# One step of a hybrid layer: FFN, LRU-pool mixer, cross-attention, FFN

A Trainium2 kernel in Tile, and a series of changes to it. Each change is traced through the code, then its result is given.

The kernel takes 512 prompt and 64 sample columns through a first FFN, a mixer of LRU and pooling branches, cross-attention to a memory, and a second FFN. TensorE takes each split operand as a rounded float32r part and a remainder and sums three products in PSUM. Weight panels arrive by DMA in the six `wr` slots and are split by ScalarE and VectorE into four `wh` and four `wl` slots. In the query loop each `query(p)` forms two of the eight query chunks from seven block products over `nx`, writes prompt columns to `qq` and sample columns to `z`, and the following query multiplies `z` with cached keys into `sps`. Order comes from tracked reads and writes, from slot reuse, and from manual edges that `mm` adds while `"ff"` is open or `pinned` is set.

## The inputs

The reference program's inputs, by name, type and shape:

~~~text
x_prompt: float32 [1, 512, 1024]
x_sample: float32 [8, 8, 1024]
mem_prompt: float32 [1, 256, 1024]
state_conv: float32 [1, 8, 3, 512]
state_lru: float32 [1, 8, 512]
state_pool: float32 [1, 8, 15, 512]
cache_mem_k: float32 [1, 8, 256, 4, 256]
cache_mem_v: float32 [1, 8, 256, 4, 256]
ffn1_norm: float32 [1, 1024]
ffn1_w_gate: float32 [1, 1024, 2816]
ffn1_w_up: float32 [1, 1024, 2816]
ffn1_w_down: float32 [1, 2816, 1024]
mix_norm: float32 [1, 1024]
w_in: float32 [1, 1024, 1536]
conv_w: float32 [1, 4, 512]
conv_b: float32 [1, 512]
lru_wa: float32 [1, 8, 64, 64]
lru_ba: float32 [1, 512]
lru_wx: float32 [1, 8, 64, 64]
lru_bx: float32 [1, 512]
lru_lambda: float32 [1, 512]
pool_w: float32 [1, 4, 128, 128]
pool_scale: float32 [1, 512]
w_out: float32 [1, 1024, 1024]
xattn_norm: float32 [1, 1024]
mem_norm: float32 [1, 1024]
xattn_wq: float32 [1, 1024, 1024]
xattn_wk: float32 [1, 1024, 1024]
xattn_wv: float32 [1, 1024, 1024]
xattn_wo: float32 [1, 1024, 1024]
ffn2_norm: float32 [1, 1024]
ffn2_w_gate: float32 [1, 1024, 2816]
ffn2_w_up: float32 [1, 1024, 2816]
ffn2_w_down: float32 [1, 2816, 1024]
final_norm: float32 [1024]
~~~

## The kernel

This version passes the check below. Parts that the changes do not touch are left out, as marked.

~~~python
from collections import deque
from contextlib import ExitStack
import concourse.bass as bass
import concourse.tile as tile
from concourse import mybir
from concourse.masks import make_identity
from concourse._compat import with_exitstack
F32 = mybir.dt.float32
F32R = mybir.dt.float32r
AF = mybir.ActivationFunctionType
ALU = mybir.AluOpType
AX = mybir.AxisListType
PSUM = bass.MemoryType.PSUM
P = 128
DC = 8
TP, TS = 512, 64
T = TP + TS
HT = T // 2
FFC = 22
STD = (3, 2)
FAST = 4
PLAIN = (16, 2), (18, 4)
NQ = DC // 2
TAIL = ((0, 320), (320, T))
WARM = 6
WRB, WSB = 6, 4
KP = DC // 2
N11, N12, N21, N22, T1, T2, T3 = range(7)
T4 = N12
LC = 4
NB, ST = 8, 8
CW = 4
CS = TP + CW - 1
CE = CS + NB * (ST + CW - 1)
CN = CE - (CW - 1)
LB, PB = 12, 4
PW = 15
PS = TP + PW
PE_ = PS + NB * (ST + PW)
WINS = (2, 4, 8, 16)
ML = 256
XH, HD = 4, 256
EPS = 1e-6
NEG = {"g1": 0, "g2": 1, "gx": 0}
_C = {}
_n = 0
for _name, _w in (
    ("g1", 8), ("gm", 8), ("gx", 8), ("g2", 8), ("gf", 8), ("gk", 8),
    ("cw", 16), ("cb", 4), ("ba", 4), ("bx", 4), ("lam", 4), ("ps", 4), ("ic", 15),
):
    _C[_name] = _n
    _n += _w
NCONST = _n
NSTATE = LC * NB * 3 + LC * NB + LC * NB * PW
O_PC, O_SC = 0, 12
O_PL, O_SL = 108, 112
O_PP, O_SP = 144, 204
NSMALL = 684
@with_exitstack
def hybrid_step(ctx, tc, a):
    nc = tc.nc
    v, s, te = nc.vector, nc.scalar, nc.tensor
    const = ctx.enter_context(tc.tile_pool(name="const", bufs=1))
    wp = ctx.enter_context(tc.tile_pool(name="wp", bufs=WSB))
    rows = ctx.enter_context(tc.tile_pool(name="rows", bufs=2))
    now, ends = {}, {}
    def begin(name, **kw):
        cm = tc.tile_pool(name=name, reuse_waits="tile", **{"bufs": 1, **kw})
        now[name] = cm.__enter__()
        ends[name] = cm
        return now[name]
    def end(*names):
        for name in names:
            ends.pop(name).__exit__(None, None, None)
            now.pop(name)
    def f(ap):
        return ap.bitcast(F32)
    def halves(ap):
        return ap.rearrange("p (h n) -> p h n", h=2)
    def bank(name):
        return now["ps"].tile([P, 2, 512], F32, tag="ps", bufs=4, name=name)
    cst = const.tile([P, NCONST], F32, name="cst")
    nc.scalar.dma_start(cst, a["consts"])
    def col(name, i=0):
        c = _C[name] + i
        return cst[:, c:c + 1]
    x = const.tile([P, DC, T], F32, name="x")
    pair_ = const.tile([P, 2], F32, name="ones")
# ... lines 89 to 91 left out
    ident = const.tile([P, P], F32, name="ident")
    make_identity(nc, ident)
    mean = const.tile([P, P], F32R, name="mean")
    v.tensor_scalar(mean, ident, 0.0, 1.0 / (DC * P), op0=ALU.mult, op1=ALU.add)
    neg = const.tile([P, 2, DC], F32, name="neg")
    def negate(*names):
        for name in names:
            v.tensor_scalar(neg[:, NEG[name], :], cst[:, _C[name]:_C[name] + DC], -1.0, None, op0=ALU.mult)
    negate("g1", "g2")
    def ncol(name, i=0):
        return neg[:, NEG[name], i:i + 1]
    s.activation(rows.tile([P, T], F32, tag="acc", bufs=1, name="table")[:, :1], ones, AF.Sqrt)
    begin("ff", space=PSUM)
    chain, latest, pinned = [None], [None], [False]
    def after_(i, j):
        tc.add_manual_dep(i.ins, j.ins.name, mybir.DependencyInfo(
            mybir.DependencyClass.NoSync, mybir.DependencyReason.DATA), reason="order")
    def mm(*args, **kw):
        i = te.matmul(*args, **kw)
        latest[0] = i.ins
        if "ff" in now or pinned[0]:
            if chain[0] is not None:
                tc.add_manual_dep(i.ins, chain[0].name, mybir.DependencyInfo(
                    mybir.DependencyClass.NoSync, mybir.DependencyReason.DATA), reason="order")
            chain[0] = i.ins
        return i
    warm = now["ff"].tile([P, 512], F32, tag="u", bufs=2, name="warm")
    for _ in range(WARM):
        mm(warm[:, :P], lhsT=ident, rhs=ident, start=True, stop=True)
    scratch = ctx.enter_context(tc.tile_pool(name="scratch", bufs=1, space=bass.MemoryType.DRAM))
    dsum = [scratch.tile([NQ, P, 2, 2 * P], F32, name=f"dsum{i}") for i in range(FAST)]
# ... lines 123 to 127 left out
    def background(n=1):
        for _ in range(min(n, len(jobs) + len(added))):
            go_ = []
            if len(added) > 1 or not jobs:
                out, more = added.popleft()
                go_.append(nc.gpsimd.dma_start(out, more, accum_op=ALU.add))
            if jobs:
                out, first, more = jobs.popleft()
                go_.append(nc.gpsimd.dma_start(out, first))
                added.append((out, more))
            for i in go_:
                tc.add_manual_dep(i.ins, latest[0].name, mybir.DependencyInfo(
                    mybir.DependencyClass.Sync, mybir.DependencyReason.DATA), reason="pace")
    cast, first = [None], [None]
    def split(hi, lo, src, scale=None):
        if scale is None:
            i = cast[0] = s.copy(hi, src)
            if first[0] is not None:
                after_(i, first[0])
            return v.tensor_tensor(out=lo, in0=src, in1=f(hi), op=ALU.subtract)
        s.activation(hi, src, AF.Copy, scale=scale)
        return v.scalar_tensor_tensor(out=lo, in0=src, scalar=scale, in1=f(hi), op0=ALU.mult, op1=ALU.subtract)
    def panel(dram, n, m, name, behind=None, load_behind=None):
        raw = wp.tile([P, n, m], F32, tag="wr", bufs=WRB, name=f"wr_{name}")
        i = nc.sync.dma_start(raw, dram)
        if load_behind is not None:
            after_(i, load_behind)
        hi = wp.tile([P, n, m], F32R, tag="wh", name=f"wh_{name}")
        lo = wp.tile([P, n, m], F32R, tag="wl", name=f"wl_{name}")
        i = split(hi, lo, raw)
        if behind is not None:
            after_(i, behind)
        return hi, lo
    def mm3(out, w, xx, first, last):
        (wh, wl), (xh, xl) = w, xx
        steps = ((wh, xh), (wh, xl), (wl, xh))
        for i, (lhs, rhs) in enumerate(steps):
            for o, r in zip(out, rhs):
                mm(o, lhsT=lhs, rhs=r, start=first and i == 0, stop=last and i == 2)
    def outs(ps, n=HT):
        return [ps[:, h, :n] for h in range(2)]
    def project(ps, w, xx, order=range(DC), hs=(0, 1), first=True, last=True):
        order = list(order)
        for i, k in enumerate(order):
            mm3([ps[:, h, :HT] for h in hs], (w[0][:, k, :], w[1][:, k, :]),
                [[t[:, k, h * HT:(h + 1) * HT] for h in hs] for t in xx],
                first and i == 0, last and i == len(order) - 1)
    def operand(name, pool):
        return [pool.tile([P, DC, T], F32R, tag="A", bufs=2, name=f"{name}{i}") for i in "hl"]
    class Norm:
        def __init__(self, gain, name, pool):
            self.gain, self.name = gain, name
            self.xx = operand(name, pool)
            self.acc = rows.tile([P, T], F32, tag="acc", bufs=1, name=f"acc_{name}")
        def split(self, j):
            split(self.xx[0][:, j, :], self.xx[1][:, j, :], x[:, j, :], col(self.gain, j))
        def add(self, j):
            self.split(j)
            square_sum(self.acc, j)
        def start(self, ps):
            self.q = row_factor([self.acc], self.name, ps[:, 1, :])
        def rstd(self):
            return spread(self.q, self.name)
        def rstd_wide(self):
            return row_factor_wide(self.acc, self.name)
    def square_sum(acc, j, c0=0, c1=T):
        if j == 0:
            s.activation(acc[:, c0:c1], x[:, j, c0:c1], AF.Square)
        else:
            sq = rows.tile([P, T], F32, tag="sq", name="sq")[:, :c1 - c0]
            s.activation(sq, x[:, j, c0:c1], AF.Square)
            v.tensor_add(acc[:, c0:c1], acc[:, c0:c1], sq)
    def blocks(n, parts=2):
        h = n // parts
        return [i * h + o for i in range(parts) for o in sorted({*range(0, h - P + 1, P), h - P})]
    def row_factor(accs, name, ps, n=T, parts=2):
# ... lines 204 to 206 left out
        u, y, q = (rows.tile([P, 8], F32, tag=f"rf{i}", bufs=1, name=f"rf{i}_{name}")[:, :k] for i in range(3))
        for i, o in enumerate(offs):
            for j, part in enumerate(accs):
                mm(ps[:, i:i + 1], lhsT=part[:, o:o + P], rhs=ones, start=j == 0, stop=j == len(accs) - 1)
        s.activation(y, ps, AF.Sqrt, bias=eps)
        v.tensor_scalar(u, ps, EPS, None, op0=ALU.add)
        rsqrt(q, u, y)
        return q
    def rsqrt(q, u, y):
        v.reciprocal(q, y)
        v.scalar_tensor_tensor(out=y, in0=u, scalar=-0.5, in1=q, op0=ALU.mult, op1=ALU.mult)
        v.tensor_mul(y, y, q)
        return v.scalar_tensor_tensor(out=q, in0=y, scalar=1.5, in1=q, op0=ALU.add, op1=ALU.mult)
    def row_factor_wide(acc, name, n=T):
        h = n // 2
        ps = bank(f"mw_{name}")
        r = rows.tile([P, n], F32, tag=f"rstd{n}", bufs=1, name=f"rstd_{name}")
        parts_ = [rows.tile([P, T], F32R, tag="sq", name=f"acc{q}_{name}")[:, :n] for q in "hl"]
# ... lines 225 to 228 left out
        u, y = (rows.tile([P, T], F32, tag="sq", name=f"{q}_{name}")[:, :n] for q in ("var", "t"))
# ... lines 230 to 237 left out
    def spread(q, name, n=T):
# ... lines 239 to 243 left out
        r = rows.tile([P, n], F32, tag=f"rstd{n}", bufs=1, name=f"rstd_{name}")
        s.copy(halves(r), pr[:, :, :h])
        return r
    class HalfNorm(Norm):
        def __init__(self, gain, name, pool, acc=True, tiles=None):
            self.gain, self.name = gain, name
            self.xx = tiles or [[pool.tile([P, 2, 7, HT], F32R, tag="S", bufs=4, name=f"{name}{q}{i}") for i in range(2)]
                       for q in "hl"]
            self.acc = rows.tile([P, T], F32, tag="acc", bufs=1, name=f"acc_{name}") if acc else None
        def part(self, q, p, b):
            return self.xx[q][p // 2][:, p % 2, b, :]
        def split(self, j):
            b = N11 + 2 * (j % 2)
            hi, lo = (q[j // 4][:, j // 2 % 2, b:b + 2, :] for q in self.xx)
            split(hi, lo, halves(x[:, j, :]), ncol(self.gain, j))
        def sums(self, p, t):
# ... lines 260 to 263 left out
            b = halves(rows.tile([P, T], F32, tag="sq", name=f"b_{self.name}{p}"))
# ... lines 265 to 272 left out
        def last(self, i, t):
            self.last_sum(i, t)
            self.last_split(i, t)
        def last_split(self, i, t):
            hi, lo = (q[i] for q in self.xx)
            split(hi[:, :, T4, :], lo[:, :, T4, :], t)
# ... lines 279 to 285 left out
    def product(out, w, n, b, start):
        for k in range(KP):
            for i, (qw, qx) in enumerate(((0, 0), (0, 1), (1, 0))):
                mm(out, lhsT=w(qw, k), rhs=n.part(qx, k, b), start=start and k == 0 and i == 0,
                   stop=k == KP - 1 and i == 2, skip_group_check=True)
    def ffn(name, n, fp, turn, plain, head=False):
        wstd, wgu, wq, wd = (a[f"{name}_{q}"] for q in ("s", "gu", "d", "dp"))
        def single(tag, nm_):
            return now["ff"].tile([P, 512], F32, tag=tag, bufs={"u": 2, "d": 4}.get(tag, 1), name=nm_)
        def small_tile(nm_):
            return fp.tile([P, HT], F32, tag="pc", bufs=2, name=nm_)
        def full_tile(nm_):
            return fp.tile([P, T], F32, tag="e", bufs=3, name=nm_)
        def raw_tile(nm_):
            return wp.tile([P, 2, KP, P], F32, tag="wr", bufs=WRB, name=nm_)
        def std(ps, w, ks):
            for k in ks:
                mm3(ps, (w[0][:, k, :], w[1][:, k, :]),
                    [[n.part(q, k // 2, N11 + 2 * (k % 2) + h) for h in range(2)] for q in range(2)],
                    k == 0, k == DC - 1)
        def accumulators(i):
            if (plain - i) % 2:
                return [[single("d", f"{q}{h}") for h in range(2)] for q in ("pg", "pu")]
            return [single("u", f"pg{h}") for h in range(2)], [single(tag, f"pu{tag}") for tag in "ca"]
        def pieces(ps, sb):
            return [(q[:, :HT], sb[:, h * HT:(h + 1) * HT]) for h, q in enumerate(ps)]
        def cols(ps):
            return [q[:, :HT] for q in ps]
# ... lines 314 to 324 left out
        def parts_of(src, nm_):
            w = [wp.tile([P, 2, KP, P], F32R, tag=tag, name=f"{tag}_{nm_}") for tag in ("wh", "wl")]
            split(*w, src)
            if out_[0] is not None and nm_ == "e":
                after_(cast[0], out_[0])
            return [lambda q, k, i=i: w[q][:, i, k, :] for i in range(2)]
        def load_11(f, behind=None):
            if f < FFC:
                raws[f] = [raw_tile("r0")]
                i = nc.sync.dma_start(raws[f][0], wgu[f - plain, :, 0:2])
                if behind is not None:
                    after_(i, behind)
# ... lines 337 to 349 left out
        def load_22(f):
            if f < FFC:
                raw22[f] = wp.tile([P, KP, P], F32, tag="wr", bufs=WRB, name="r22")
                nc.sync.dma_start(raw22[f], wgu[f - plain, :, 3])
        def prepare_e(f):
            if f < FFC:
                W[f] = {}
                W[f]["E"], W[f]["11"] = parts_of(raws[f][0], "e")
# ... lines 358 to 363 left out
        def prepare_h(f):
            if f < FFC:
                W[f]["12"], W[f]["H"] = parts_of(raws.pop(f)[1], "h")
        def prepare_22(f):
            w = [wp.tile([P, KP, P], F32R, tag=tag, name=f"{tag}_22") for tag in ("wh", "wl")]
            split(*w, raw22.pop(f))
            W[f]["22"] = lambda q, k: w[q][:, k, :]
# ... lines 371 to 373 left out
        def fetch(i):
            if i < len(panels) and i not in fetched:
# ... lines 376 to 378 left out
                fetched[i] = wp.tile([P, fg, P], F32, tag="wr", bufs=WRB, name=f"wr_d{j}")
                nc.sync.dma_start(fetched[i], wd[j, :, c0:c0 + fg, :])
        def make(i, pool=None):
            if i < len(panels) and i not in wdown:
                fetch(i)
                gi, j = panels[i]
                if pool is None:
                    w = [fp.tile([P, PLAIN[gi][1], P], F32R, tag=tag, bufs=3, name=f"{tag}{j}") for tag in ("dh", "dl")]
                else:
                    w = [pool.tile([P, PLAIN[gi][1], P], F32R, name=f"t{q}{j}") for q in "hl"]
                split(*w, fetched[i])
                wdown[i] = w
        def down(gi, after=None):
            c0, fg = PLAIN[gi]
            pd = {}
            def step(j, k):
# ... lines 395 to 406 left out
                elif k == fg - 1:
                    add = rows.tile([P, T], F32, tag="sq", name="add")
# ... lines 409 to 412 left out
        def go(m):
            for _ in range(min(m, len(steps))):
                some = steps.popleft()
                for q, *at in some if isinstance(some, list) else [some]:
                    q(*at)
        def hidden(f):
            b = 2 * (f % 2)
            return [q[:, b:b + 2, :].rearrange("p h n -> p (h n)") for q in pairs[f // 2]]
        raw, raw22, pairs, t2 = {}, {}, {}, {}
        def pair(p):
            pairs[p] = [fp.tile([P, 7, HT], F32R, tag=tag, bufs=3, name=f"{tag}{p}") for tag in ("ph", "pl")]
# ... lines 424 to 441 left out
        def build_plain(f):
            if f // 2 not in pairs:
                pair(f // 2)
            split(*hidden(f), raw[f])
        draw, dparts, made, taken = {}, {}, [0], [None]
        td = fp.tile([P, 4, 2, P], F32, name="td")
        def slot(i, k):
            return td[:, (i + k) % 4]
        def fetch_pair(i, half):
            if i < FAST * NQ:
# ... lines 452 to 458 left out
                if half == 0:
                    t = draw[i] = fp.tile([P, 2, P], F32, tag="t2", bufs=2, name=f"t2{i}")
                    nc.sync.dma_start(t, wq[g, q, :, 3 * head])
        def ensure(n):
            while made[0] < min(n, 4 * FAST * NQ):
                i, k = divmod(made[0], 4)
                w = [fp.tile([P, 2, 2, P], F32R, tag=tag, bufs=3, name=f"{tag}{i}{k}") for tag in ("dh", "dl")]
# ... lines 466 to 487 left out
        def quick(g):
# ... lines 489 to 495 left out
            def take(dst, src, sign):
                taken[0] = s.activation(dst, src, AF.Copy, scale=0.5 * sign)
            def s11(i):
                ensure(4 * i + 2)
                ps[i] = cols([single("d", q) for q in ("dU", "dC", "dA", "dD")])
                U, C, A, D = ps[i]
                put(i, "11", N11, U, True)
                s.copy(A, U)
            def sE(i):
                U, C, A, D = ps[i]
                put(i, "E", T1, C, True)
                t = halves(rows.tile([P, T], F32, tag="acc", bufs=1, name="add_e"))
# ... lines 508 to 511 left out
            def sF(i):
                ensure(4 * i + 3)
                U, C, A, D = ps[i]
                put(i, "F", T2, U, False)
                s.copy(D, U)
            def s12(i):
                U, C, A, D = ps[i]
                put(i, "12", N21, A, False)
                ps[i, 1] = rows.tile([P, T], F32, tag="sq", name="add_1")
                take(ps[i, 1][:, :HT], A, -1)
            def sH(i):
                ensure(4 * i + 4)
                U, C, A, D = ps[i]
                put(i, "H", T3, U, False)
                ps[i, 2] = rows.tile([P, T], F32, tag="sq", name="add_2")
                take(ps[i, 2][:, HT:], U, 1)
            def sG(i):
                ensure(4 * i + 5)
                U, C, A, D = ps[i]
# ... lines 531 to 534 left out
            def s22(i):
                U, C, A, D = ps[i]
# ... lines 537 to 542 left out
        if head:
            xs = [fp.tile([P, DC * P], F32, tag=tag, bufs=3, name=f"xs_{tag}{i}") for i in range(2) for tag in ("ph", "pl")]
        ts = [fp.tile([P, 2, 3, HT], F32, tag=tag, bufs=3, name=f"t_{tag}") for tag in ("ph", "pl")]
        ps0, ps1 = accumulators(0), accumulators(1)
        if head:
            ws = [[wp.tile([P, DC, P], dt, tag=tag, bufs=bufs, name=f"{tag}_0{i}")
# ... lines 549 to 572 left out
        if head:
            u, y, q = (rows.tile([P, 8], F32, tag=f"rf{i}", bufs=1, name=f"rf{i}_{n.name}")[:, :5] for i in range(3))
            ms = rows.tile([P, T], F32, tag="acc", bufs=1, name=f"ms_{n.name}")[:, :5]
# ... lines 576 to 602 left out
        r = rows.tile([P, T], F32, tag=f"rstd{T}", bufs=1, name=f"rstd_{n.name}")
# ... lines 604 to 635 left out
        def fill():
            go(1)
        def finish_chunk(c):
            w, U, g = c
            product(U, w["22"], n, T4, False)
            v.tensor_mul(g[:, :HT], U, g[:, :HT])
# ... lines 642 to 651 left out
        for f in range(plain, FFC):
            w = W[f]
            U, C, A = (single(tag, f"p{tag}")[:, :HT] for tag in "uca")
# ... lines 655 to 737 left out
        i = s.activation(rows.tile([P, T], F32, tag="acc", bufs=1, name="table")[:, :1], ones, AF.Sqrt)
        after_(i, cast[0])
        ws = [wdown[gi * DC + j] for j in range(DC)]
        acc = rows.tile([P, T], F32, tag="acc", bufs=1, name="acc_f")
        pds = {}
        def factors(c0, c1, q):
            pr = single("d", "rs")[:, :c1 - c0]
            for i, o in enumerate(blocks(c1 - c0, 1)):
                mm(pr[:, o:o + P], lhsT=q[:, i:i + 1].to_broadcast([P, P]), rhs=ident, start=True, stop=True)
            return pr
        def finish(engine, queue, c0, c1, j0, j1, rr):
            y = x[:, j0:j1, c0:c1]
            engine.tensor_tensor(out=y, in0=y, in1=rr.unsqueeze(1).to_broadcast([P, j1 - j0, c1 - c0]), op=ALU.mult)
            queue.dma_start(a["o_y"][:, j0:j1, c0:c1], y)
        for c0, c1 in TAIL:
            late = []
            for j in range(DC):
# ... lines 755 to 770 left out
                else:
                    sq = rows.tile([P, T], F32, tag="sq", name="sq")[:, :c1 - c0]
# ... lines 773 to 781 left out
                if c0 and j == 4:
                    pr = factors(0, c0, q)
                    rb = tp.tile([P, c0], F32, name="rb")
# ... lines 785 to 793 left out
        rb = tp.tile([P, c1 - c0], F32, name="rb_1")
# ... lines 795 to 800 left out
    def to_mixer():
        nonlocal nm
        end("s1")
        nm = Norm("gm", "nm", begin("r1", side="right"))
        return nm.add
# ... lines 806 to 811 left out
    if True:
        small = mp.tile([P, NSMALL], F32, name="small")
        yy = operand("y", now["r2"])
        st = mp.tile([P, NSTATE], F32, name="st")
# ... lines 816 to 819 left out
        gwh = mp.tile([P, 3 * LC, P], F32R, name="gwh")
        gwl = mp.tile([P, 3 * LC, P], F32R, name="gwl")
        for c0, c1 in ((0, 2 * LC), (2 * LC, 3 * LC)):
            gw = wp.tile([P, c1 - c0, P], F32, tag="wr", bufs=WRB, name="gw")
            nc.sync.dma_start(gw, a["gw"][:, c0:c1, :])
            split(gwh[:, c0:c1, :], gwl[:, c0:c1, :], gw)
        def tiny(name):
            return mp.tile([P, LC], F32, name=name)
# ... lines 828 to 852 left out
        def seqs(buf, start, step, off, n):
            q = buf[:, start:start + NB * step].rearrange("p (b k) -> p b k", k=step)
            return q[:, :, off:off + n]
        def small_view(o, c, n, m=None):
            if m is None:
                return small[:, o + c * n:o + (c + 1) * n]
            return small[:, o + c * n * m:o + (c + 1) * n * m].rearrange("p (b k) -> p b k", k=m)
        def ltemp(name, dt=F32, **kw):
            return mp.tile([P, CN], dt, tag="l", bufs=LB, name=name, **kw)
        def ptemp(n, name, dt=F32):
            return mp.tile([P, n], dt, tag="p", bufs=PB, name=name)
# ... lines 864 to 866 left out
        def proj(kind, c):
            base = {"l": 0, "g": LC, "p": 2 * LC}[kind]
            ps[kind, c] = bank(f"in_{kind}{c}")
            project(ps[kind, c], panel(a["w_in"][base + c], DC, P, "i"), nm.xx)
            background()
        def lru_in(c):
            u = mp.tile([P, CE], F32, tag="u", bufs=2, name=f"u{c}")
# ... lines 874 to 889 left out
        CH = CN // 2
        def lru_gates(c):
            uc, *ux = ucs[c]
            ri[c] = []
            for k, bias in ((0, "ba"), (LC, "bx")):
                pg = bank(f"pg{c}_{k}")
                mm3(outs(pg, CH), (gwh[:, k + c, :], gwl[:, k + c, :]),
                    [[q[:, h * CH:(h + 1) * CH] for h in range(2)] for q in ux], True, True)
                g = ltemp(f"ri{k}_{c}")
                s.activation(halves(g), pg[:, :, :CH], AF.Sigmoid, bias=col(bias, c))
                ri[c].append(g)
            v.tensor_mul(ri[c][1], ri[c][1], uc)
        def lru_scan(cs):
            for c in cs:
                aa = ltemp(f"aa{c}")
                m = mp.tile([P, CN], F32, tag="u", bufs=2, name=f"m{c}")
# ... lines 906 to 910 left out
                v.tensor_scalar(rg, rg, -1.0, 0.0, op0=ALU.mult, op1=ALU.max)
                v.memset(seqs(aa, TP, ST + CW - 1, CW - 2, 1), 0.0)
                aas[c] = aa
            for c in cs:
                m, h = ri[c]
                roots.append(s.activation(m, m, AF.Sqrt))
                v.tensor_mul(m, m, h)
                v.tensor_copy(seqs(m, TP, ST + CW - 1, CW - 2, 1), st_lru[:, c, :].unsqueeze(2))
                v.tensor_tensor_scan(h, aas[c], m, 0.0, op0=ALU.mult, op1=ALU.add)
                g_.tensor_copy(small_view(O_PL, c, 1), h[:, TP - 1:TP])
                g_.tensor_copy(small_view(O_SL, c, NB, 1), seqs(h, TP, ST + CW - 1, ST + CW - 2, 1))
                hs[c] = h
        def pool_in(c):
            e = ptemp(PE_, f"pe{c}")
            g_.memset(e[:, 0:PW], 0.0)
            g_.tensor_copy(seqs(e, PS, ST + PW, 0, PW), st_pool[:, c])
            evict(e, PW, ST + PW, PW, ps["p", c])
            g_.tensor_copy(small_view(O_PP, c, PW), e[:, TP:TP + PW])
            g_.tensor_copy(small_view(O_SP, c, NB, PW), seqs(e, PS, ST + PW, ST, PW))
            es[c] = e
        def pool_delta(c):
# ... lines 932 to 939 left out
            d = rows.tile([P, T], F32, tag="sq", name=f"pd{c}")
            v.scalar_tensor_tensor(out=d[:, :TP], in0=cur[:, PW:PS], scalar=1.0 / win, in1=e[:, PW:PS],
                                   op0=ALU.mult, op1=ALU.subtract)
            v.scalar_tensor_tensor(out=d[:, TP:].rearrange("p (b k) -> p b k", k=ST),
                                   in0=seqs(cur, PS, ST + PW, PW, ST), scalar=1.0 / win,
                                   in1=seqs(e, PS, ST + PW, PW, ST), op0=ALU.mult, op1=ALU.subtract)
            t = mp.tile([P, PW], F32, tag="pt", name=f"pt{c}")
            v.tensor_mul(t[:, :win - 1], cur[:, PW:PW + win - 1], cst[:, _C["ic"]:_C["ic"] + win - 1])
            v.tensor_sub(d[:, :win - 1], t[:, :win - 1], e[:, PW:PW + win - 1])
            split(*es[c], d)
        def pool_out(c):
            po = bank(f"po{c}")
            mm3(outs(po), (gwh[:, 2 * LC + c, :], gwl[:, 2 * LC + c, :]),
                [[q[:, h * HT:(h + 1) * HT] for h in range(2)] for q in es[c]], True, True)
            split(halves(yy[0][:, LC + c, :]), halves(yy[1][:, LC + c, :]), po[:, :, :HT], col("ps", c))
        def gate_in(c):
            gs[c] = ltemp(f"g{c}")[:, :T]
            return v.tensor_mul(halves(gs[c]), ps["g", c][:, :, :HT], halves(r))
        def gate_out(c):
            g = gs[c]
            v.tensor_mul(g[:, :TP], g[:, :TP], hs[c][:, :TP])
            q = g[:, TP:].rearrange("p (b k) -> p b k", k=ST)
            v.tensor_mul(q, q, seqs(hs[c], TP, ST + CW - 1, CW - 1, ST))
            split(yy[0][:, c, :], yy[1][:, c, :], g)
        proj("l", 0)
        nm.start(ps["l", 0])
        proj("p", 0)
        r = nm.rstd()
        lru_in(0)
        pool_in(0)
# ... lines 970 to 1000 left out
            gate_out(c)
    nc.sync.dma_start(a["o_small"], small)
    end("mix")
    negate("gx")
    xl, xp = begin("xl"), begin("xa")
    spare = [now["r1"].tile([P, DC * T], F32R, tag="A", bufs=2, name=f"nx{i}0") for i in "hl"]
    nx = HalfNorm("gx", "nx", None, tiles=[
        [q[:, :14 * HT].rearrange("p (a b n) -> p a b n", a=2, b=7),
         xl.tile([P, 4096], F32R, tag="S", bufs=2, name=f"nx{i}1")[:, :14 * HT].rearrange(
             "p (a b n) -> p a b n", a=2, b=7)] for i, q in zip("hl", spare)])
    if True:
        def xtemp(n, name):
            return rows.tile([P, T], F32, tag="sq", name=name)[:, :n]
        memh = [wp.tile([P, DC // 2, ML], F32, tag="wr", bufs=WRB, name=f"mem{i}") for i in range(2)]
        mem = [memh[i // 4][:, i % 4, :] for i in range(DC)]
        for i in range(2):
            nc.sync.dma_start(memh[i], a["memT"][:, 4 * i:4 * i + 4, :])
        macc = xp.tile([P, ML], F32, tag="macc", name="macc")
        def mem_square(j):
            if j == 0:
                s.activation(macc, mem[j], AF.Square)
            else:
                sq = rows.tile([P, ML], F32, tag="sq", name="msq")
                s.activation(sq, mem[j], AF.Square)
                v.tensor_add(macc, macc, sq)
        def halves_sums(i):
            t = wp.tile([P, 2, KP, P], F32, tag="wr", bufs=WRB, name=f"t_nx{i}").rearrange("p a k n -> p (a k n)")
            nx.sums(i, t[:, :3 * HT].rearrange("p (a n) -> p a n", a=3))
        wos = []
        for j in range(DC):
            wos.append((bank(f"wo{j}"), panel(a["w_out"][j], DC, P, "o", freed if j else None)))
            project(*wos[j], yy, range(LC, DC), last=False)
            if j < 2:
                continue
            for i in range(3) if j == 2 else (j,):
                project(*wos[i], yy, range(LC), first=False)
                v.tensor_add(halves(x[:, i, :]), wos[i][0][:, :, :HT], halves(x[:, i, :]))
                nx.add(i)
                if i in (1, 3):
                    halves_sums(i // 2)
            for i in range(3 * j - 6, min(3 * j - 3, DC)):
                mem_square(i)
            background()
            if j == 5:
                mq = row_factor([macc], "mem", wos[j][0][:, 1, :], ML)
            if j == 6:
                mr = spread(mq, "mem", ML)
                mh, ml = (xp.tile([P, DC, ML], F32R, name=f"m{q}") for q in "hl")
                for i in range(DC):
                    v.scalar_tensor_tensor(out=mem[i], in0=mem[i], scalar=col("gk", i), in1=mr,
                                           op0=ALU.mult, op1=ALU.mult)
                    split(mh[:, i, :], ml[:, i, :], mem[i])
        qq = operand("q", now["r2"])
        kk = xp.tile([P, 2, DC, ML], F32R, name="kk")
        def mem_k(j):
            w = panel(a["wk"][j], DC, P, "k")
            ps = bank(f"k{j}")
            for k in range(DC):
                mm3([ps[:, 0, :ML]], (w[0][:, k, :], w[1][:, k, :]), [[mh[:, k, :]], [ml[:, k, :]]],
                    k == 0, k == DC - 1)
            split(kk[:, 0, j, :], kk[:, 1, j, :], ps[:, 0, :ML])
            o = (xp if j % 2 else rows).tile([P, ML], F32, tag="macc" if j % 2 else f"rstd{ML}", bufs=1, name=f"ko{j}")
            s.copy(o, ps[:, 0, :ML])
            nc.scalar.dma_start(a["o_k"][:, j, :], o)
            return ps
        def sample_scores(js, **kw):
            for j in js:
                for g, t in enumerate(keys(j, **kw)):
                    nc.sync.dma_start(t, a["ck"][g, j])
                    for b in range(4):
                        mm(sps[b * 32:(b + 1) * 32, g, :ML], lhsT=z[:, 4 * g + b, j % 2, :],
                                  rhs=t[:, b, :], start=j == 0, stop=j == DC - 1)
        def keys(j, tags=("wr", "wr")):
            return [wp.tile([P, 4, ML], F32, tag=tag, bufs=WRB if tag == "wr" else WSB, name=f"ck{g}{j}")
                    for g, tag in enumerate(tags)]
        raws, W = {}, {}
        def load_q(p):
            if p < KP:
                r0, r1 = (wp.tile([P, 2, KP, P], F32, tag="wr", bufs=WRB, name=f"q{i}_{p}") for i in "01")
                r2 = wp.tile([P, KP, P], F32, tag="wr", bufs=WRB, name=f"q2_{p}")
                nc.sync.dma_start(r0, a["wqs"][p, :, 0:2])
                nc.sync.dma_start(r2, a["wqs"][p, :, 3])
                nc.sync.dma_start(r1[:, 0], a["wqs"][p, :, 2])
                raws[p] = r0, r1, r2
        def pair_of(src, nm_):
            w = [wp.tile([P, 2, KP, P], F32R, tag=tag, name=f"{tag}_q{nm_}") for tag in ("wh", "wl")]
            split(*w, src)
            return [lambda q, k, i=i: w[q][:, i, k, :] for i in range(2)]
        def prepare_q(p, what):
            if p >= KP:
                return
            r0, r1, r2 = raws[p]
            w = W.setdefault(p, {})
            if what == "e":
                v.tensor_add(r1[:, 1], r0[:, 0], r0[:, 1])
                v.tensor_add(r0[:, 0], r0[:, 0], r2)
                w["E"], w["11"] = pair_of(r0, "e")
            elif what == "g":
                v.tensor_add(r0[:, 1], r0[:, 1], r0[:, 0])
                v.tensor_add(r0[:, 0], r0[:, 1], r1[:, 0])
                w["G"], w["F"] = pair_of(r0, "g")
            elif what == "h":
                w["12"], w["H"] = pair_of(r1, "h")
            else:
                t = [wp.tile([P, KP, P], F32R, tag=tag, name=f"{tag}_q22") for tag in ("wh", "wl")]
                split(*t, r2)
                w["22"] = lambda q, k: t[q][:, k, :]
                del raws[p]
        def query_out(q, j):
            split(qq[0][:, j, :TP], qq[1][:, j, :TP], q[:, :TP])
            h = j // 2
            v.tensor_copy(z[:, :, j % 2, h * ST:(h + 1) * ST], q[:, TP:].rearrange("p (b k) -> p b k", k=ST))
        def query(p):
            w = W[p]
            t0, t1 = bank(f"qu{p}"), bank(f"qc{p}")
            U, A, C = t0[:, 0, :HT], t0[:, 1, :HT], t1[:, 0, :HT]
            q0, q1 = (xtemp(T, f"q{2 * p + e}") for e in range(2))
            product(U, w["11"], nx, N11, True)
            s.copy(q0[:, :HT], U)
            prepare_q(p, "h")
            product(C, w["E"], nx, T1, True)
            s.copy(q1[:, HT:], C)
            prepare_q(p, "22")
            if p:
                sample_scores((2 * p - 2, 2 * p - 1))
            product(U, w["F"], nx, T2, False)
            s.copy(q0[:, HT:], U)
            product(A, w["12"], nx, N21, True)
            v.tensor_add(q0[:, :HT], A, q0[:, :HT])
            product(U, w["H"], nx, T3, False)
            v.tensor_add(q1[:, HT:], U, q1[:, HT:])
            product(C, w["G"], nx, N22, False)
            v.tensor_add(q0[:, HT:], C, q0[:, HT:])
            nc.gpsimd.memset(z, 0.0)
            v.scalar_tensor_tensor(out=q0, in0=q0, scalar=-1.0, in1=r, op0=ALU.mult, op1=ALU.mult)
            query_out(q0, 2 * p)
            prepare_q(p + 1, "e")
            prepare_q(p + 1, "g")
            product(U, w["22"], nx, T4, False)
            v.tensor_mul(q1[:, HT:], q1[:, HT:], r[:, HT:])
            v.tensor_mul(q1[:, :HT], U, r[:, :HT])
            query_out(q1, 2 * p + 1)
            load_q(p + 2)
        for j in range(DC):
            mem_k(j)
            if j == 2:
                r = nx.rstd_wide()
            if j in (1, 3):
                halves_sums(j // 2 + 2)
            if j == 4:
                load_q(0)
            if j == 6:
                prepare_q(0, "e")
            if j > 5:
                nx.last(j - 6, halves(rows.tile([P, T], F32, tag="sq", name=f"t4_nx{j}")))
        load_q(1)
        prepare_q(0, "g")
        sps = bank("ss")
        z = rows.tile([P, T], F32, tag="acc", bufs=1, name="z")[:, :2 * NB * 4 * ST].rearrange(
            "p (b e k) -> p b e k", b=NB, e=2)
        pinned[0], chain[0] = True, latest[0]
        for p in range(KP):
            query(p)
        pinned[0] = False
        vv = now["r1"].tile([P, 2, 2, XH * HD], F32R, tag="A", bufs=2, name="vv")
        def mem_v(h):
            ps = bank(f"v{h}")
            for half in range(2):
                w = panel(a["wv"][h, :, half * 4:half * 4 + 4, :], 4, HD, "v")
                for k in range(4):
                    kd = half * 4 + k
                    for m in range(2):
                        ms = slice(m * P, (m + 1) * P)
                        steps = ((mh, 0), (mh, 1), (ml, 0))
                        for i, (lhs, wi) in enumerate(steps):
                            te.matmul(ps[:, m, :HD], lhsT=lhs[:, kd, ms], rhs=w[wi][:, k, :],
                                      start=kd == 0 and i == 0, stop=kd == DC - 1 and i == 2)
            hs_ = slice(h * HD, (h + 1) * HD)
            split(vv[:, 0, :, hs_], vv[:, 1, :, hs_], ps[:, :, :HD])
            o = xtemp(2 * HD, f"vo{h}").rearrange("p (m n) -> p m n", m=2)
            return lambda: (v.tensor_copy(o, ps[:, :, :HD]), nc.scalar.dma_start(a["o_v"][:, :, hs_], o))
        def softmax(pt, ps, n, name):
            mx = xp.tile([P, 4], F32, tag="mx", bufs=2, name=f"mx{name}")
            sm = xp.tile([P, 4], F32, tag="sm", bufs=2, name=f"sm{name}")
# ... lines 1185 to 1192 left out
        def prompt_scores(h):
            ps = bank(f"s{h}")
            pv = ps.rearrange("p a (b n) -> p (a b) n", n=ML)
            for t in range(4):
                tsl = slice(t * P, (t + 1) * P)
                for e in range(2):
                    j = 2 * h + e
                    mm3([pv[:, t, :]], (qq[0][:, j, tsl], qq[1][:, j, tsl]),
                        [[kk[:, 0, j, :]], [kk[:, 1, j, :]]], e == 0, e == 1)
            softmax(prob[h % 2], pv, 4, f"p{h}")
        pps = {}
        def prompt_turn(h):
            pt = prob[h % 2]
            tp = bank(f"t{h}")
            for m in range(2):
                for t in range(4):
                    te.transpose(tp[:, m, t * P:(t + 1) * P], pt[:, t, m * P:(m + 1) * P], ident)
            pp = xl.tile([P, 2, 2, TP], F32R, tag="S", bufs=2, name=f"pp{h}")
            for m in range(2):
                split(pp[:, 0, m], pp[:, 1, m], tp[:, m])
            pps[h] = pp
        def prompt_values(h):
            pp = pps[h]
            po = bank(f"o{h}")
            for e in range(2):
                j = 2 * h + e
                for m in range(2):
                    hs_ = slice(j * P, (j + 1) * P)
                    mm3([po[:, e, :]], (vv[:, 0, m, hs_], vv[:, 1, m, hs_]),
                        [[pp[:, 0, m, :]], [pp[:, 1, m, :]]], m == 0, m == 1)
                split(qq[0][:, j, :TP], qq[1][:, j, :TP], po[:, e, :])
        def sample_turn():
            tp = bank("st")
            for g in range(2):
                for m in range(2):
                    te.transpose(tp[:, g, m * P:(m + 1) * P], pst[:, g, m * P:(m + 1) * P], ident)
            v.tensor_copy(pss, tp[:, :, :2 * P].rearrange("p g (m n) -> p g m n", m=2))
        def sample_values(b):
            g, q = divmod(b, 4)
            ps = bank(f"sv{b}")
            for m in range(2):
                t = wp.tile([P, XH * HD], F32, tag=("wh", "wl")[m], name=f"cv{b}{m}")
                nc.sync.dma_start(t, a["cv"][b, m])
                for h in range(XH):
                    te.matmul(ps[h * 32:(h + 1) * 32, 0, :HD], lhsT=pss[:, g, m, q * 32:(q + 1) * 32],
                              rhs=t[:, h * HD:(h + 1) * HD], start=m == 0, stop=m == 1)
            s.copy(so[b % 4], ps[:, 0, :HD])
        def sample_back(b):
            for e in range(2):
                te.transpose(ot[:, e, (b % 4) * P:(b % 4 + 1) * P], so[b % 4][:, e * P:(e + 1) * P], ident)
        def sample_out(g):
            for e in range(2):
                for hl in range(XH):
                    src = ot[:, e, :].rearrange("p (b n) -> p b n", b=4)[:, :, hl * 40:hl * 40 + ST]
                    c0 = TP + g * 4 * ST
                    dst = [q[:, 2 * hl + e, c0:c0 + 4 * ST].rearrange("p (b k) -> p b k", k=ST) for q in qq]
                    split(dst[0], dst[1], src)
        wos = [None] * DC
        def ahead(j):
            wos[j] = wos[j] or (bank(f"xo{j}"), panel(a["wo"][j], DC, P, "x"))
        def out(j, ks, hs, first, last):
            ahead(j)
            project(*wos[j], qq, ks, hs, first, last)
        mem_v(0)()
        sample_scores((DC - 2, DC - 1), tags=("wh", "wl"))
        at = now["r1"].tile([P, DC * T], F32, tag="A", bufs=2, name="at")
        prob = [at[:, i * 4 * ML:(i + 1) * 4 * ML].rearrange("p (t n) -> p t n", n=ML) for i in range(2)]
        c0 = 8 * ML
        pst = at[:, c0:c0 + 2 * ML].rearrange("p (g n) -> p g n", n=ML)
        pss = at[:, c0 + 2 * ML:c0 + 4 * ML].rearrange("p (g m n) -> p g m n", g=2, m=2)
        so = [at[:, c0 + (4 + i) * HD:c0 + (5 + i) * HD] for i in range(4)]
        softmax(pst, sps[:, :, :ML], 2, "s")
        prompt_scores(0)
        copy = mem_v(1)
# ... lines 1267 to 1286 left out
        sample_values(7)
        out(0, range(6), (0,), True, False)
        ot = bank("ot1")
        for b in range(4, 8):
            sample_back(b)
        sample_out(1)
        prompt_turn(3)
        out(1, range(6), (0,), True, False)
        prompt_values(3)
        first[0] = None
        end("xa", "xl")
        n2 = HalfNorm("g2", "n2", begin("s2"))
        for j in range(DC):
            if j < 2:
                out(j, range(6), (1,), True, False)
                out(j, range(6, 8), (0, 1), False, True)
            else:
                out(j, range(8), (0, 1), True, True)
            if j < DC - 1:
                ahead(j + 1)
# ... lines 1307 to 1309 left out
            if j % 2:
                n2.sums(j // 2, now["r1"].tile([P, 3, HT], F32, tag="A", bufs=2, name=f"t_n2{j}"))
    assert not jobs and not added
    end("r2", "r1", "ps")
    begin("ff", space=PSUM)
    def to_tail():
        end("s2")
        begin("tail")
    ffn("f2", n2, begin("f2", side="right"), to_tail, STD[1])
    end("f2", "tail", "ff")
_OUTS = {
    "o_y": (P, DC, T),
    "o_small": (P, NSMALL),
    "o_k": (P, DC, ML),
    "o_v": (P, 2, XH * HD),
}
def _inputs(i):
    import numpy as np
    def panels(w, m=P):
        k, n = w.shape
        return w.reshape(k // P, P, n // m, m).transpose(2, 1, 0, 3)
    def chunks(w):
        w = w.reshape(*w.shape[:-1], -1, P)
        return np.moveaxis(w, (-1, -2), (0, 1))
    def flat(w):
        return w.reshape(P, -1)
# ... lines 1336 to 1351 left out
    def diag(w):
        o = np.zeros((LC, P, P), w.dtype)
        for c in range(LC):
            for k in range(2):
                o[c, k * 64:(k + 1) * 64, k * 64:(k + 1) * 64] = w[2 * c + k]
        return o
# ... lines 1358 to 1385 left out
    def rows_(lo, n, lead):
        q = sm[:, lo:lo + n].reshape(P, LC, *lead)
        return np.moveaxis(q, (0, 1), (-1, -2)).reshape(*lead, LC * P)
# ... lines 1389 to 1396 left out
def kernel(**inputs):
# ... lines 1398 to 1402 left out
    a = {k: nc.dram_tensor(k, q.shape, mybir.dt.from_np(q.dtype), kind="ExternalInput").ap()
         for k, q in arrays.items()}
    for k, shape in _OUTS.items():
        a[k] = nc.dram_tensor(k, shape, F32, kind="ExternalOutput").ap()
# ... lines 1407 to 1411 left out
~~~

## The check

Each version is built for the chip and then run in the instruction-level simulator with its race detector on. The run must end, and the outputs must be finite and agree with the reference within bounds. A version can fail by a data race (a PSUM bank conflict among them), a semaphore race, a deadlock, NaN or inf, wrong values, a read of memory that it has not written, or a refusal by the build. The simulator fills memory that was never written with NaN and refuses most reads of bytes that still belong to an earlier tile. Tile gives a tile its slot at its first write; tiles of one tag take their slots in the order in which the code first writes them, while other ready work may be reordered; a deadlock over slots is found when the kernel is built.

## Change 1, to the kernel above

~~~diff
--- before.py
+++ after.py
@@ -102,14 +102,14 @@
         return neg[:, NEG[name], i:i + 1]
     s.activation(rows.tile([P, T], F32, tag="acc", bufs=1, name="table")[:, :1], ones, AF.Sqrt)
     begin("ff", space=PSUM)
-    chain, latest, pinned = [None], [None], [False]
+    chain, latest = [None], [None]
     def after_(i, j):
         tc.add_manual_dep(i.ins, j.ins.name, mybir.DependencyInfo(
             mybir.DependencyClass.NoSync, mybir.DependencyReason.DATA), reason="order")
     def mm(*args, **kw):
         i = te.matmul(*args, **kw)
         latest[0] = i.ins
-        if "ff" in now or pinned[0]:
+        if "ff" in now:
             if chain[0] is not None:
                 tc.add_manual_dep(i.ins, chain[0].name, mybir.DependencyInfo(
                     mybir.DependencyClass.NoSync, mybir.DependencyReason.DATA), reason="order")
@@ -1068,7 +1068,7 @@
                 for g, t in enumerate(keys(j, **kw)):
                     nc.sync.dma_start(t, a["ck"][g, j])
                     for b in range(4):
-                        mm(sps[b * 32:(b + 1) * 32, g, :ML], lhsT=z[:, 4 * g + b, j % 2, :],
+                        te.matmul(sps[b * 32:(b + 1) * 32, g, :ML], lhsT=z[:, 4 * g + b, j % 2, :],
                                   rhs=t[:, b, :], start=j == 0, stop=j == DC - 1)
         def keys(j, tags=("wr", "wr")):
             return [wp.tile([P, 4, ML], F32, tag=tag, bufs=WRB if tag == "wr" else WSB, name=f"ck{g}{j}")
@@ -1158,10 +1158,8 @@
         sps = bank("ss")
         z = rows.tile([P, T], F32, tag="acc", bufs=1, name="z")[:, :2 * NB * 4 * ST].rearrange(
             "p (b e k) -> p b e k", b=NB, e=2)
-        pinned[0], chain[0] = True, latest[0]
         for p in range(KP):
             query(p)
-        pinned[0] = False
         vv = now["r1"].tile([P, 2, 2, XH * HD], F32R, tag="A", bufs=2, name="vv")
         def mem_v(h):
             ps = bank(f"v{h}")
~~~

The change removes the `pinned` flag that chained the matmuls of the query loop in code order and issues the `sample_scores` products through `te.matmul` instead of `mm`. Two things are to be checked: whether the `wr`, `wh` and `wl` slots can always be handed on without that chain, and whether the accumulations in `U`, `A`, `C` and `sps` keep their order from `start` to last read.

`prepare_q(p, "22")` makes the last read of `raws[p]`, so three of the six `wr` slots come free beside `raws[p + 1]`. `sample_scores` asks for four `keys` tiles; the fourth waits for matmuls of an earlier one, which need a DMA, the `z` filled in `query(p - 1)` and the banks of `sps`, all given by earlier code. `load_q(p + 2)` waits for these matmuls or for earlier last reads of `raws` tiles. In `wh` and `wl`, `"e"` of `p + 1` needs the `11` and `E` products done, `"g"` needs `F` and `G`, and the next `"h"` and `"22"` need `12`, `H` and `22`. Each wait points to earlier code, so no circle forms.

`U`, `A` and `C` are `t0[:, 0]`, `t0[:, 1]` and `t1[:, 0]`, three separate 2 KiB banks. Tracked accesses to the same bytes keep `s.copy(q0[:, :HT], U)` between the `11` and `F` products, and so on to `v.tensor_mul(q1[:, :HT], U, r[:, :HT])`. In `sps`, `g` picks the bank and `b * 32` the quadrant. The Trainium skill ("PSUM — Partial Sum Buffer") says a start clears only the written bank and quadrants, so the eight groups stay apart, each adding `j` from 0 to 7 before `softmax` reads.

Verdict: it passes the check.

Result: the version passed the check.

## Change 2, on top of change 1

~~~diff
--- before.py
+++ after.py
@@ -1127,11 +1127,11 @@
             s.copy(q0[:, HT:], U)
             product(A, w["12"], nx, N21, True)
             v.tensor_add(q0[:, :HT], A, q0[:, :HT])
+            load_q(p + 2)
             product(U, w["H"], nx, T3, False)
             v.tensor_add(q1[:, HT:], U, q1[:, HT:])
             product(C, w["G"], nx, N22, False)
             v.tensor_add(q0[:, HT:], C, q0[:, HT:])
-            nc.gpsimd.memset(z, 0.0)
             v.scalar_tensor_tensor(out=q0, in0=q0, scalar=-1.0, in1=r, op0=ALU.mult, op1=ALU.mult)
             query_out(q0, 2 * p)
             prepare_q(p + 1, "e")
~~~

The change adds a second `load_q(p + 2)` to `query`, ahead of the `w["H"]` product, and removes the `nc.gpsimd.memset(z, 0.0)`. Two things are to be checked: whether every column of `z` that `sample_scores` reads as `lhsT` holds zero or the right head's query, and whether the six `wr` slots can serve the earlier loads beside `raws[p + 1]` and the `keys` tiles.

`z` has 512 columns in use: 8 samples, 2 chunks, 32 columns each. In `query(0)`, `query_out(q0, 0)` and `query_out(q1, 1)` write `h * ST:(h + 1) * ST`, which is 0 to 7 of each 32. `query(1)` then calls `sample_scores((0, 1))`, whose `lhsT=z[:, 4 * g + b, j % 2, :]` reads all 32, so 24 columns per operand have no writer. `z` has tag `"acc"` with `bufs=1`, and those bytes still belong to the accumulator of `nx`. The first such matmul is a refused read.

A chip would be harmed too, because old sums of squares would enter the scores. A second fault comes one query later: head 0's queries stay in columns 0 to 7 and meet head 1's keys at `j` 2 and 3.

For `wr`, `prepare_q(p, "22")` has already made the last read of `raws[p]`. With `raws[p + 1]` holding three slots, the four `keys` tiles pass through the other three, and the added `load_q(p + 2)` waits for their matmuls or the reads of `raws[p]`, all earlier in the code. The call left at the end of `query` waits for earlier work too, such as the loads of the added call, whose tiles nothing reads. The slots serve; the unwritten part of `z` decides.

Verdict: it reads memory that it has not written, or goes out of bounds.

Result: the version read memory that it had not written, or went out of bounds.

~~~text
RuntimeError: Attempt to read data for sbuf tensor z_7098 (id: 831) accessed memory that's potentially conflicting with
  - acc_nx_6149 (line 252, id: 723)
~~~

## Change 3, on top of change 1

This one passes the check and is taken as given; later changes start from it.

~~~diff
--- before.py
+++ after.py
@@ -1015,7 +1015,7 @@
         mem = [memh[i // 4][:, i % 4, :] for i in range(DC)]
         for i in range(2):
             nc.sync.dma_start(memh[i], a["memT"][:, 4 * i:4 * i + 4, :])
-        macc = xp.tile([P, ML], F32, tag="macc", name="macc")
+        macc = xp.tile([P, ML], F32, name="macc")
         def mem_square(j):
             if j == 0:
                 s.activation(macc, mem[j], AF.Square)
@@ -1052,6 +1052,11 @@
                     split(mh[:, i, :], ml[:, i, :], mem[i])
         qq = operand("q", now["r2"])
         kk = xp.tile([P, 2, DC, ML], F32R, name="kk")
+        zs = {}
+        def clear(p):
+            zs[p] = f(spare[p % 2])[:, 14 * HT:14 * HT + 2 * NB * 4 * ST].rearrange(
+                "p (b e k) -> p b e k", b=NB, e=2)
+            nc.gpsimd.memset(zs[p], 0.0)
         def mem_k(j):
             w = panel(a["wk"][j], DC, P, "k")
             ps = bank(f"k{j}")
~~~

## Change 4, on top of change 3

~~~diff
--- before.py
+++ after.py
@@ -1001,7 +1001,6 @@
             gate_out(c)
     nc.sync.dma_start(a["o_small"], small)
     end("mix")
-    negate("gx")
     xl, xp = begin("xl"), begin("xa")
     spare = [now["r1"].tile([P, DC * T], F32R, tag="A", bufs=2, name=f"nx{i}0") for i in "hl"]
     nx = HalfNorm("gx", "nx", None, tiles=[
~~~

The change removes the `negate("gx")` call that stood between the end of the mixer and the creation of `nx`. Two things are to be checked: whether row `NEG["gx"]` of `neg`, shared with `g1`, holds the negated `gx` gain when `nx.split` reads it through `ncol`, and whether the queries that `query_out` writes into `qq` carry the gain and sign that the reference expects.

`NEG = {"g1": 0, "g2": 1, "gx": 0}` gives `g1` and `gx` the same row of `neg`. The call `negate("g1", "g2")` near the top fills row 0 from the eight `cst` columns at `_C["g1"]`, which is 0; the `gx` gain sits in columns 16 to 23. `nx` is built with gain `"gx"`, and its `split` scales `x[:, j, :]` by `ncol(self.gain, j)`, which is `neg[:, 0, j:j + 1]`. That memory is written, so the read is accepted, but it holds minus `g1`.

`product` contracts these blocks with the `wqs` weights, so minus `g1` times `x` enters the queries' sums over 1024 channels in place of minus the `gx` gain times `x`. `scalar=-1.0` still cancels the sign in `q0`. The factor `r` is per column and comes from squares of `x` without a gain, so it cannot replace a per-channel gain inside the sum.

The wrong queries go through `qq` into the prompt scores and through `z` into the sample scores, then through `wo` into `x` and `o_y`. Keys and values use `col("gk", i)`, and `o_small` is stored earlier, so those outputs keep their values while both parts of `o_y` come out wrong.

Verdict: it gives wrong values.

Result: the version gave wrong values.

~~~text
output 0 (1, 512, 1024): relative error 4.039e-01 (under 2e-2 is asked for); farthest at (0, 0, 381): -28.5886287689209 for 38.909515380859375
output 1 (8, 8, 1024): relative error 5.136e-02 (under 2e-2 is asked for); farthest at (4, 7, 951): 1.0351661443710327 for -5.063436985015869
output 2 (1, 1, 3, 512): relative error 1.162e-06 (under 2e-2 is asked for); farthest at (0, 0, 1, 395): 1.2582037448883057 for 1.2582000494003296
output 3 (1, 1, 512): relative error 2.353e-06 (under 2e-2 is asked for); farthest at (0, 0, 471): 0.9982767105102539 for 0.9982677698135376
output 4 (1, 1, 15, 512): relative error 1.176e-06 (under 2e-2 is asked for); farthest at (0, 0, 10, 338): -0.8915739059448242 for -0.8915691375732422
[cut]
~~~

## Change 5, on top of change 3

~~~diff
--- before.py
+++ after.py
@@ -1064,20 +1064,22 @@
                 mm3([ps[:, 0, :ML]], (w[0][:, k, :], w[1][:, k, :]), [[mh[:, k, :]], [ml[:, k, :]]],
                     k == 0, k == DC - 1)
             split(kk[:, 0, j, :], kk[:, 1, j, :], ps[:, 0, :ML])
-            o = (xp if j % 2 else rows).tile([P, ML], F32, tag="macc" if j % 2 else f"rstd{ML}", bufs=1, name=f"ko{j}")
+            o = f(qq[0])[:, j, :ML]
             s.copy(o, ps[:, 0, :ML])
             nc.scalar.dma_start(a["o_k"][:, j, :], o)
             return ps
-        def sample_scores(js, **kw):
-            for j in js:
-                for g, t in enumerate(keys(j, **kw)):
+        def sample_scores(js, to):
+            for j, tiles in zip(js, to):
+                for g, t in enumerate(tiles):
                     nc.sync.dma_start(t, a["ck"][g, j])
                     for b in range(4):
-                        te.matmul(sps[b * 32:(b + 1) * 32, g, :ML], lhsT=z[:, 4 * g + b, j % 2, :],
+                        te.matmul(sps[b * 32:(b + 1) * 32, g, :ML], lhsT=zs[j // 2][:, 4 * g + b, j % 2, :],
                                   rhs=t[:, b, :], start=j == 0, stop=j == DC - 1)
-        def keys(j, tags=("wr", "wr")):
-            return [wp.tile([P, 4, ML], F32, tag=tag, bufs=WRB if tag == "wr" else WSB, name=f"ck{g}{j}")
-                    for g, tag in enumerate(tags)]
+        def in_weights(j):
+            return [wp.tile([P, 4, ML], F32, tag=("wh", "wl")[g], name=f"ck{g}{j}") for g in range(2)]
+        def in_queries(j):
+            return [f(q)[:, j:j + 2, :].rearrange("p c n -> p (c n)")[:, :4 * ML].rearrange("p (b n) -> p b n", b=4)
+                    for q in qq]
         raws, W = {}, {}
         def load_q(p):
             if p < KP:
@@ -1114,9 +1116,10 @@
         def query_out(q, j):
             split(qq[0][:, j, :TP], qq[1][:, j, :TP], q[:, :TP])
             h = j // 2
-            v.tensor_copy(z[:, :, j % 2, h * ST:(h + 1) * ST], q[:, TP:].rearrange("p (b k) -> p b k", k=ST))
+            v.tensor_copy(zs[h][:, :, j % 2, h * ST:(h + 1) * ST], q[:, TP:].rearrange("p (b k) -> p b k", k=ST))
         def query(p):
             w = W[p]
+            clear(p)
             t0, t1 = bank(f"qu{p}"), bank(f"qc{p}")
             U, A, C = t0[:, 0, :HT], t0[:, 1, :HT], t1[:, 0, :HT]
             q0, q1 = (xtemp(T, f"q{2 * p + e}") for e in range(2))
@@ -1127,16 +1130,17 @@
             s.copy(q1[:, HT:], C)
             prepare_q(p, "22")
             if p:
-                sample_scores((2 * p - 2, 2 * p - 1))
+                sample_scores((2 * p - 2, 2 * p - 1),
+                              (in_queries(6), in_queries(4) if p < 3 else in_weights(2 * p - 1)))
             product(U, w["F"], nx, T2, False)
             s.copy(q0[:, HT:], U)
             product(A, w["12"], nx, N21, True)
             v.tensor_add(q0[:, :HT], A, q0[:, :HT])
+            load_q(p + 2)
             product(U, w["H"], nx, T3, False)
             v.tensor_add(q1[:, HT:], U, q1[:, HT:])
             product(C, w["G"], nx, N22, False)
             v.tensor_add(q0[:, HT:], C, q0[:, HT:])
-            nc.gpsimd.memset(z, 0.0)
             v.scalar_tensor_tensor(out=q0, in0=q0, scalar=-1.0, in1=r, op0=ALU.mult, op1=ALU.mult)
             query_out(q0, 2 * p)
             prepare_q(p + 1, "e")
@@ -1145,7 +1149,6 @@
             v.tensor_mul(q1[:, HT:], q1[:, HT:], r[:, HT:])
             v.tensor_mul(q1[:, :HT], U, r[:, :HT])
             query_out(q1, 2 * p + 1)
-            load_q(p + 2)
         for j in range(DC):
             mem_k(j)
             if j == 2:
@@ -1154,15 +1157,14 @@
                 halves_sums(j // 2 + 2)
             if j == 4:
                 load_q(0)
+            if j == 5:
+                load_q(1)
             if j == 6:
                 prepare_q(0, "e")
             if j > 5:
                 nx.last(j - 6, halves(rows.tile([P, T], F32, tag="sq", name=f"t4_nx{j}")))
-        load_q(1)
         prepare_q(0, "g")
         sps = bank("ss")
-        z = rows.tile([P, T], F32, tag="acc", bufs=1, name="z")[:, :2 * NB * 4 * ST].rearrange(
-            "p (b e k) -> p b e k", b=NB, e=2)
         for p in range(KP):
             query(p)
         vv = now["r1"].tile([P, 2, 2, XH * HD], F32R, tag="A", bufs=2, name="vv")
@@ -1257,7 +1259,7 @@
             ahead(j)
             project(*wos[j], qq, ks, hs, first, last)
         mem_v(0)()
-        sample_scores((DC - 2, DC - 1), tags=("wh", "wl"))
+        sample_scores((DC - 2, DC - 1), (in_weights(DC - 2), in_weights(DC - 1)))
         at = now["r1"].tile([P, DC * T], F32, tag="A", bufs=2, name="at")
         prob = [at[:, i * 4 * ML:(i + 1) * 4 * ML].rearrange("p (t n) -> p t n", n=ML) for i in range(2)]
         c0 = 8 * ML
~~~

The change stages `ko` and most sample keys in `qq`, replaces `z` by per-query `zs` regions in `spare`, and issues `load_q` earlier. Two things are to be checked: whether `wr` has a slot for the panels of `mem_k(6)` and `mem_k(7)` after `load_q(0)` and `load_q(1)`, and whether each borrowed region of `qq` and `spare` is free when written and intact until its last read.

`load_q(0)` follows `mem_k(4)` and takes three `wr` slots for `r0`, `r2` and `r1`. `load_q(1)` now follows `mem_k(5)` and takes three more: 3 + 3 = 6, all of `WRB`. The next `wr` tile is `raw` in the `panel` call of `mem_k(6)`. The earliest last read among the six is that of pair 0's `r0`, in the split of `prepare_q(0, "g")` after the loop; its `r1` and `r2` are read until `"h"` and `"22"` in `query(0)`, and pair 1 is read later still.

That split writes `wh` and `wl` tiles, which come behind `hi` and `lo` of `mem_k(6)` in their tags. `hi` is cast from `raw`. So `raw` waits for `r0`, `r0` for the `"g"` split, that split for `hi`, and `hi` for `raw`. The circle is closed and the build deadlocks.

The borrowed regions play no part. `zs` uses columns 4032 to 4543 of 4608, above the 4032 of `nx`; keys placed in chunks 4 to 7 of `qq` are read by code that precedes the `query_out` calls overwriting them.

Verdict: it deadlocks.

Result: the version deadlocked.

~~~text
DeadlockException: Deadlock detected!
Tile wr_k_6995 (needed by I-6996, InstDMACopy from kernel.py::152) is waiting for a slot of tag 'wr' of pool 'wp' (bufs=6); all of that tag's slots are held by q0_0_6948, q0_1_6989, q1_0_6949, q1_1_6990, q2_0_6950, q2_1_6991.
If the tiles on a line above must be live at the same time, raise bufs= for their tag or give some of them another tag.
  line 1412, in kernel: with tile.TileContext(nc) as tc:
~~~
